# A change to a kernel

A Trainium2 kernel in raw Bass. Each change is traced through the code before it is run; then its result is given, and at the end why.

## The inputs

From the reference program:

~~~python
D_MODEL = 1024
BATCH = 1
SEQ = 128
DEPTH = 1
DEC_BATCH = 1
DEC_SEQ = 256
PAST_LEN = 128
GRID_W = 64
D_MIX = D_MODEL
D_RNN = D_MIX // 2
D_FOURIER = D_MIX - D_RNN
RNN_HEADS = 8
RNN_HEAD_DIM = D_RNN // RNN_HEADS
CONV_W = 4
CONV_LEFT = 2
RG_C = 8.0
FOURIER_GROUPS = 4
FOURIER_GROUP_DIM = D_FOURIER // FOURIER_GROUPS
D_IN = 2 * D_RNN + D_FOURIER
N_GROUPS = 4
EXPERTS_PER_GROUP = 4
N_EXPERTS = N_GROUPS * EXPERTS_PER_GROUP
TOP_K = 2
D_EXPERT = D_MODEL // 2
ALPHA = (2.0 * DEPTH) ** 0.25
BETA = (8.0 * DEPTH) ** -0.25
LN_EPS = 1e-5
N_MOD = 6
kernel_name = "hybrid_rglru_fnet_hmoe_flow_step"
~~~

The reference program's inputs, by name, type and shape:

~~~text
x_prompt: float32 [1, 128, 1024]
x_sample: float32 [1, 256, 1024]
state_rglru: float32 [1, 1, 2, 512]
c: float32 [1, 1024]
c_ctx: float32 [1024]
ln_in_g: float32 [1024]
ln_in_b: float32 [1024]
w_ada: float32 [1, 1024, 6144]
b_ada: float32 [1, 6144]
w_in: float32 [1, 1024, 1536]
conv_w: float32 [1, 4, 512]
conv_b: float32 [1, 512]
rg_wa: float32 [1, 2, 8, 64, 64]
rg_ba: float32 [1, 2, 512]
rg_wi: float32 [1, 2, 8, 64, 64]
rg_bi: float32 [1, 2, 512]
rg_lam: float32 [1, 2, 512]
fn_w: float32 [1, 4, 128, 128]
fn_b: float32 [1, 512]
w_out: float32 [1, 1024, 1024]
ln1_g: float32 [1, 1024]
ln1_b: float32 [1, 1024]
router_g_w: float32 [1, 1024, 4]
router_g_b: float32 [1, 4]
router_e_w: float32 [1, 1024, 16]
router_e_b: float32 [1, 16]
ex_w_gate: float32 [1, 16, 1024, 512]
ex_w_up: float32 [1, 16, 1024, 512]
ex_w_down: float32 [1, 16, 512, 1024]
ln2_g: float32 [1, 1024]
ln2_b: float32 [1, 1024]
~~~

## The kernel

This version passes the check below. Parts that the changes do not touch are left out, as marked.

~~~python
from contextlib import ExitStack
import numpy as np
import concourse.bass as bass
from concourse import mybir
F32 = mybir.dt.float32
F32R = mybir.dt.float32r
BF16 = mybir.dt.bfloat16
I32 = mybir.dt.int32
ALU = mybir.AluOpType
ACT = mybir.ActivationFunctionType
AX = mybir.AxisListType
P = 128
D = 1024
KD = D // P
# ... lines 15 to 21 left out
NE = 16
NG = 4
EPG = NE // NG
FE = D // 2
KF = FE // P
# ... lines 27 to 46 left out
G2_AT = NE - 3
BY_ROWS = 7
EMPTY = NSLOT + CAP
C_ID = 0
# ... lines 51 to 62 left out
SH1, SC1, G1, SH2, SC2, G2 = range(6)
# ... lines 64 to 93 left out
def build(nc, t):
    ctx = ExitStack()
    with ctx:
        def sem(name):
            return ctx.enter_context(nc.semaphore(name))
        def at(name, off, shape, dt=F32):
            return nc.alloc_sbuf_tensor_at(name, shape, dt, offset=off)
        base = (nc._sbuf_addr_for_side("left") + 31) // 32 * 32
        RB = UNIT * 4
        ring = [at(f"ring{s}", base + s * RB, [P, UNIT]) for s in range(RING)]
        o = base + RING * RB
        xn = at("xn", o, [P, NT, D])
        o += NT * D * 4
        place = [o]
        def keep(name, shape, dt=F32):
            n = int(np.prod(shape[1:])) * (2 if dt == BF16 else 4)
            n = (n + 31) // 32 * 32
            place[0] += n
            return at(name, place[0] - n, shape, dt)
        cst0 = place[0]
        cst = keep("cst", [P, NCONST])
        tri_ones = keep("tri_ones", [P, 2, P], BF16)
# ... lines 116 to 121 stand in the diff
        modT = keep("modT", [P, 6 * KD, 2])
        cols = keep("cols", [P, NA + NB])
        cond = keep("cond", [P, KD, 2])
        cmod = keep("cmod", [P, 2, KD, 2])
        bga = keep("bga", [P, 16])
        slotd = at("slotd", place[0], [P, 2, NT])
        ab = at("ab", place[0] + 32, [P, 2])
        spl = keep("spl", [P, 6, 8])
        stat = keep("stat", [P, NT, 16])
        selq = keep("selq", [P, 4], F32R)
        stin = keep("stin", [P, 16])
        small = keep("small", [P, 8])
        pw = keep("pw", [P, 2, NT])
        wk = keep("wk", [P, 2, NT])
        comb = keep("comb", [P, NT, NE])
        totoff = keep("totoff", [P, 2, NE])
        io = keep("io", [P, 1 + PASSES, NE])
        cnt = keep("cnt", [P, 1 + NE + PASSES * NE], I32)
        rowid = keep("rowid", [P, 2, NT], I32)
        wrow = keep("wrow", [P, 2, NT])
        wr = keep("wr", [P, KD, 32])
        rb = keep("rb", [P, NG + NE])
        lg = keep("lg", [P, NT, NG + NE])
        router0 = place[0]
# ... lines 146 to 149 left out
        stq = at("stq", place[0], [P, 24])
        rs = keep("rs", [P, 12, NT])
        seltmp = at("seltmp", router0, [P, TOK])
        A0 = place[0]
# ... lines 154 to 173 left out
        hTs = at("hTs", A0 + 38912, [P, KF, CAP])
# ... lines 175 to 187 left out
        g2r = at("g2r", rows0 + 4 * D * 4, [P, 2, D])
# ... lines 189 to 204 left out
        gtmp = at("gtmp", o, [P, 3, 4, W])
        pos = at("pos", o, [P, NT, D // 2])
        o += max(3 * 4 * W * 4, 2 * D * 4)
        xc = at("xc", o, [P, CR, W]); o += CR * W * 4
        xpad = at("xpad", o, [P, CR, XW + 1]); o += CR * (XW + 1) * 4
        lnin = at("lnin", A0, [P, 2, D])
        yfs = at("yfs", o, [P, CR, TOK])
        wbd = at("wbd", o, [P, 16, P]); o += 16 * P * 4
        assert o <= B0, (o, B0)
        rowA = at("rowA", B0 + 2 * RB, [P, P])
        rowB = at("rowB", B0 + 2 * RB + P * 4, [P, P])
        PS = ctx.enter_context(nc.psum_tensor("PS", [P, 8, 512], F32))
        s = {n: sem(n) for n in (
            "const_in iota_in rowA_in rowB_in lnin_in wbd_in smallw_in ln1_in ln2_in rtr_in cols_ps "
            "cols_sb cond_done zeroed ln_xhat xT_ps xT_sb mrow_sb modT_ps mod_sb h_done win_ps win_sb "
            "conv_done gate_ps gate_act rec_v mult_done q_done ta_done sq_done scan_done gelu_t gelu_th "
            "gelu_done yr_done mixed_ps mixed_sb z_ps z_sb f_ps yf_sb g1p_done row_ps row_sb mix_ps x1n "
            "x1_done mod2_done xh_ps ev_act ev_dve h2b_ps x1T_sb x1b_ps h2hi h2lo h2T_sb bg1_in part_ps lgT_sb lg_ps assign_done gap_done rank_ps route_done "
            "pos_pool p1_used state_done st_ps st_row st_out tri_done dve_step act_step pool_step "
            "pw_done selA_done sel_done prow_ps prow_sb disp_ps disp_sb tail0 io_done comb_done "
# ... lines 225 to 231 stand in the diff
        x_in = [sem(f"x_in{i}") for i in range(NT)]
        ring_in = [sem(f"ring_in{k}") for k in range(SLOTS)]
        def unit3(buf, n=512):
            return buf[:, :].rearrange("p (k n) -> p k n", n=n)
        def need(eng, name, value):
            if isinstance(value, int) and value <= 0:
                return
            eng.wait_ge(s[name], value)
        def p1_loaded(eng, u):
# ... lines 241 to 246 stand in the diff
        wout = t["w_out"][0].rearrange("(k p) n -> p k n", p=P)
        p1_units = ([(ada, SH1 * D), (ada, SC1 * D), (win, 0), (ada, SH1 * D + 512), (ada, SC1 * D + 512)]
                    + [(win, 1024), (win, 512)]
                    + [(ada, G1 * D), (ada, G1 * D + 512), (ada, SH2 * D), (ada, SH2 * D + 512),
                       (wout, 0), (ada, G2 * D + 512), (ada, SC2 * D), (ada, SC2 * D + 512),
                       (wout, 512), (ada, G2 * D)])
        WIN_UNIT = [2, 5, 6]
        CONSUMED = [0, 1, 3, 4, 2, 7, 8, 5, 9, 10, 6, 13, 14, 11, 15, 16, 12]
        ISSUED = [0, 1, 2, 3, 4, 5, 6, 7, 9, 10, 8, 13, 14, 11, 15, 16, 12]
        WOUT_UNIT = [11, 15]
        PIECES = [[(0, 0, 512), (1, 512, 512)], [(2, 0, 512), (3, 512, 512)], [(4, 0, 512), (5, 512, 256), (1, 768, 256)]]
        def consumed(u):
            return CONSUMED.index(u) + 1
        GATE_WITHIN = {5: 1, 6: 3, 7: 4, 8: 6}
        GATE_AFTER = {4: 0, 5: 2, 7: 5, 8: 7}
        ADA = [(SH1, 0), (SC1, 0), (SH1, 1), (SC1, 1), (G1, 0), (G1, 1), (SH2, 0), (SH2, 1), (SC2, 0), (SC2, 1),
               (G2, 0), (G2, 1)]
        ADA_UNIT = [0, 1, 3, 4, 7, 8, 9, 10, 13, 14, 16, 12]
        GA, GB, GG1, GD, GE = range(5)
        MEMBERS = [(0, 1), (2, 3), (4, 5), (6, 7, 8, 9), (10, 11)]
# ... lines 267 to 282 left out
        def unit(e, j):
            if j < 2:
                return j if e == 0 else 3 * e - 1 + j + (e == LAST)
            return min(3 * e + 4, NU - 1) if e != LAST - 1 else 3 * LAST - 1
        order = sorted((unit(e, j), e, j) for e in range(NE) for j in range(3))
# ... lines 288 to 291 left out
        def used(eng, v):
            need(eng, "unit_used", v + 1)
# ... lines 294 to 302 left out
        def overflow(eng, most, body, before=None, after=None):
# ... lines 304 to 332 left out
        def _(sp):
            for i in range(NT):
                tokens = t["x_prompt"][0] if i == 0 else t["x_sample"][0, (i - 1) * P:i * P]
                sp.dma_start(xn[:, i, :], tokens).then_inc(x_in[i], 16)
                for h in range(2):
                    src = t["pos"][2 * (i - 1) + h].partition_broadcast(HALF) if i else t["pos"]
# ... lines 339 to 358 left out
            for v, e, j in [order[v] for v in (2, 3, RING, 0, 4, 5, 1)] + order[SLOTS:]:
# ... lines 360 to 368 left out
                if v == 1:
                    sp.dma_start(slot_rows[:, :], t["empty"].partition_broadcast(EMPTY + 16)).then_inc(s["empty_in"], 16)
            sp.wait_ge(s["unit_used"], NU - SLOTS + 1)
            for r, n in enumerate(("ln2_g", "ln2_b")):
                sp.dma_start(ln2[:, r, :], t[n].partition_broadcast(P)).then_inc(s["ln2_in"], 16)
# ... lines 374 to 383 left out
            for i in range(NT):
                dst = t["y_prompt"][0] if i == 0 else t["y_sample"][0, (i - 1) * P:i * P]
                for n, (c0, w_) in enumerate(((0, D),) if i < NT - 1 else ((0, 512), (512, 512))):
                    sp.wait_ge(s["fin_done"], i + n + 1)
# ... lines 388 to 390 left out
        def _(act):
# ... lines 392 to 411 left out
            def ada_rows(g):
# ... lines 413 to 417 left out
                act.copy(mrow[:, :], PS[:, SUM_BANK[g], :]).then_inc(s["mrow_sb"], 1)
            def x_cols(i):
                if i == 0:
                    act.wait_ge(s["zeroed"], 3)
                for hf in range(2):
                    act.wait_ge(s["xT_ps"], 2 * i + hf + 1)
                    act.copy(hT[:, 4 * hf:4 * hf + 4, TC[i]:TC[i] + P],
# ... lines 425 to 464 left out
            for w in range(12):
                if w == 10:
                    act.wait_ge(s["state_done"], 8)
                    for r, n in enumerate(("ln_in_g", "ln_in_b")):
                        act.dma_start(lnin[:, r, :], t[n + "_row"].partition_broadcast(P)).then_inc(s["lnin_in"], 16)
                if w == 11:
                    act.dma_start(bg1[:, :], t["colsA"][A_BADA + G1 * KD:A_BADA + (G1 + 1) * KD, :]
                                  .rearrange("a b -> (a b)").partition_broadcast(P)).then_inc(s["bg1_in"], 16)
                if w == 4:
                    act.wait_ge(s["mixed_ps"], 1)
                    for h in range(2):
                        last = act.copy(mixed[:, :, h, :], PS[:, 6 + h, :].rearrange("p (g j) -> p g j", j=P))
# ... lines 477 to 487 left out
                if w < 4:
                    act.copy(xpad[:, c, 2:2 + W], src).then_inc(s["win_sb"], 1)
                elif w < 8:
                    act.copy(xf[:, c, :], src).then_inc(s["win_sb"], 1)
                else:
                    act.copy(gr[:, c, :], src).then_inc(s["win_sb"], 1)
# ... lines 494 to 497 left out
                if w >= 8:
                    act.wait_ge(s["z_ps"], c + 1)
                    act.copy(Z[:, c % 2, 0:2, :], PS[:, 6, :].rearrange("p (i n) -> p i n", n=256))
                    act.copy(Z[:, c % 2, 2, :], PS[:, 7, 0:256]).then_inc(s["z_sb"], 1)
# ... lines 502 to 504 left out
            act.copy(tri_ones[:, :, :], dft[:, F_TRI:].rearrange("p (a n) -> p a n", n=P)).then_inc(s["tri_done"], 1)
            act.wait_ge(s["yr_done"], CR)
            for k, n in enumerate(("ln1_g", "ln1_b")):
                act.dma_start(rows[:, 2 + k, :], t[n].partition_broadcast(P)).then_inc(s["ln1_in"], 16)
            ada_rows(GD)
            def h2_cols(i, ks):
                q = 1 if i else 0
                for k in ks:
                    if k % 4 == 0:
                        act.wait_ge(s["xh_ps"], 2 * i + k // 4 + 1)
                    last = act.activation(h2T[:, k, i * P:(i + 1) * P], PS[:, 2 * i + k // 4, (k % 4) * P:(k % 4 + 1) * P],
                                          ACT.Identity, bias=modT[:, SH2 * KD + k, q:q + 1],
                                          scale=modT[:, SC2 * KD + k, q:q + 1])
# ... lines 518 to 520 left out
            def h2_high(i):
                act.wait_ge(s["h2b_ps"], i + 1)
                act.copy(by_chunk(h2H[:, i, :]), by_row(token_ps(i))).then_inc(s["h2hi"], 1)
# ... lines 524 to 539 left out
            act.copy(lgT[:, 0:2 * P], PS[:, 0, 0:2 * P]).then_inc(s["lgT_sb"], 1)
# ... lines 541 to 546 left out
            act.copy(xn[:, NT - 1, :], PS[:, 4:6, :].rearrange("p a n -> p (a n)")).then_inc(s["x1_done"], 1)
            ada_rows(GE)
            def x_out(n):
# ... lines 550 to 552 left out
                act.copy(dst, PS[:, 4 + n % 4, 0:HS]).then_inc(s["disp_sb"], 1)
            act.wait_ge(s["x1n"], NT + 1)
            for n in range(2 * KD):
                if n == KD // 2:
                    act.wait_ge(s["prow_ps"], 1)
                    act.copy(Prow[:, :, :], PS[:, 0:2, 0:TOK]).then_inc(s["prow_sb"], 1)
# ... lines 559 to 566 left out
            def rows_out(e):
                used(act, unit(e, 2))
                need(act, "row_out", 32 * (e - 1))
# ... lines 570 to 574 left out
                def few():
                    act.copy(dst[:, 0:512], PS[:, 3, :]).then_inc(s["row_sb2"], 1)
                    act.wait_ge(s["row_sb2"], e + 1)
                    need(act, "row_out", 32 * e)
# ... lines 579 to 581 left out
                def many():
                    act.copy(dst[:, :], PS[:, 3:5, :].rearrange("p a n -> p (a n)")).then_inc(s["row_sb2"], 1)
                    act.wait_ge(s["row_sb2"], e + 1)
                    need(act, "row_out", 32 * e)
# ... lines 586 to 589 left out
            def x_in(e):
# ... lines 591 to 597 left out
                if e >= 3:
                    used(act, unit(e - 2, 1))
                def few():
                    act.copy(dst[:, 0:KD // 2, 0:HALF], xTa[:, :, bass.ds(off, HALF)])
                    act.copy(dst[:, KD // 2:, 0:HALF], xTb[:, :, bass.ds(off, HALF)]).then_inc(s["xs_ready"], 1)
                def many():
                    act.copy(dst[:, 0:KD // 2, :], xTa[:, :, bass.ds(off, CAP)])
                    act.copy(dst[:, KD // 2:, :], xTb[:, :, bass.ds(off, CAP)]).then_inc(s["xs_ready"], 1)
                fork(act, n, few, many)
            def gate_tanh(e):
                used(act, unit(e, 0))
                need(act, "hid_done", e)
# ... lines 610 to 613 left out
            def hid_out(e):
                act.wait_ge(s["ht_ps"], e + 1)
                if e:
                    used(act, unit(e - 1, 2))
                fork(act, counts[e],
                     lambda: act.copy(hTs[:, 0:2, :], PS[:, turn_bank(e), 0:2 * P].rearrange("p (c n) -> p c n", n=P))
                     .then_inc(s["hts_done"], 1),
                     lambda: act.copy(hTs[:, :, :], PS[:, turn_bank(e), :].rearrange("p (c n) -> p c n", n=P))
                     .then_inc(s["hts_done"], 1))
            def y_out(e):
                used(act, unit(e, 2))
                if e == BY_ROWS:
                    act.wait_ge(s["row_out"], 32 * BY_ROWS)
                need(act, "c_ps", NT * (e - BY_ROWS))
                need(act, "yl_done", e - BY_ROWS)
                dst = y_parts(e)[0]
                fork(act, counts[e],
                     lambda: act.copy(dst[:, 0:512], PS[:, 3, :]).then_inc(s["yh_done"], 1),
                     lambda: act.copy(dst[:, :], PS[:, 3:5, :].rearrange("p a n -> p (a n)")).then_inc(s["yh_done"], 1))
            counts[0] = tokens_of(act, 0)
# ... lines 634 to 658 stand in the diff
            hid_out(LAST)
            def again(k, pb, e):
                off = act.value_load(cnt[0:1, bass.ds(pb * NE + e + 1 + NE, 1)], min_val=0, max_val=NSLOT)
                act.wait_ge(s["ov_acc"], k * NT + 1)
                act.copy(xs[0][:, 0:KD // 2, :], xTa[:, :, bass.ds(off, CAP)])
                act.copy(xs[0][:, KD // 2:, :], xTb[:, :, bass.ds(off, CAP)]).then_inc(s["ov_xs"], 1)
                act.wait_ge(s["ov_g"], k + 1)
                act.activation(sg[:, :], PS[:, 0, :], ACT.Tanh, scale=0.5).then_inc(s["ov_sg"], 1)
                act.wait_ge(s["ov_ht"], k + 1)
                act.copy(hTs[:, :, :], PS[:, 2, :].rearrange("p (c n) -> p c n", n=P)).then_inc(s["ov_hts"], 1)
                act.wait_ge(s["ov_y"], k + 1)
                act.copy(yh[:, :], PS[:, 3:5, :].rearrange("p a n -> p (a n)")).then_inc(s["ov_yh"], 1)
            overflow(act, most, again)
            for i in range(NT):
                root(2 * NT + i)
        @block.vector
        def _(dve):
            n_step = [0]
            n_norm = [0]
            def step(ins):
# ... lines 679 to 738 left out
            def mod_out(g):
# ... lines 740 to 747 left out
                link(dve.tensor_tensor(
                    modT[:, base:base + gap * n_m, :].rearrange("p (m b) t -> p m b t", b=gap)[:, :, sub:sub + 4, :],
                    PS[:, bank, p0:p0 + 8 * n_m].rearrange("p (q m t) -> p m q t", m=n_m, t=2),
                    cols[:, A_BADA + base:A_BADA + base + gap * n_m].rearrange("p (m b) -> p m b", b=gap)
                    [:, :, sub:sub + 4].unsqueeze(3).broadcast_to([P, n_m, 4, 2]), ALU.add))
                dve.nop().then_inc(s["mod_sb"], 1)
            def modulate(hf):
# ... lines 755 to 758 left out
                gcol = cols[:, A_LNG + k0:A_LNG + k0 + 4].unsqueeze(2).broadcast_to([P, 4, 2])
                bcol = cols[:, A_LNB + k0:A_LNB + k0 + 4].unsqueeze(2).broadcast_to([P, 4, 2])
                link(dve.tensor_scalar(sc1, modT[:, SC1 * KD + k0:SC1 * KD + k0 + 4, :], 1.0, None, ALU.add))
                link(dve.tensor_tensor(sh1, sc1, bcol, ALU.mult))
                link(dve.tensor_tensor(sh1, sh1, modT[:, SH1 * KD + k0:SH1 * KD + k0 + 4, :], ALU.add))
# ... lines 764 to 842 left out
            def mod2():
                sc2 = modT[:, SC2 * KD:SC2 * KD + KD, :]
                sh2 = modT[:, SH2 * KD:SH2 * KD + KD, :]
                g1col = cols[:, A_L1G:A_L1G + KD].unsqueeze(2).broadcast_to([P, KD, 2])
                b1col = cols[:, A_L1B:A_L1B + KD].unsqueeze(2).broadcast_to([P, KD, 2])
# ... lines 848 to 884 left out
            for k in range(KD // 2, KD):
                last = dve.tensor_scalar(h2T[:, k, 2 * P:3 * P], PS[:, 5, (k % 4) * P:(k % 4 + 1) * P],
                                         modT[:, SC2 * KD + k, 1:2], modT[:, SH2 * KD + k, 1:2], ALU.mult, ALU.add)
# ... lines 888 to 893 left out
            link(dve.tensor_tensor(lg[:, :, :], PS[:, 0, TOK:TOK + NT * 20].rearrange("p (i n) -> p i n", n=20),
                                   rb[:, :].unsqueeze(1).broadcast_to([P, NT, 20]), ALU.add))
            gl, el = lg[:, :, 0:NG], lg[:, :, NG:]
            def wide(v, n):
                return v.unsqueeze(2).broadcast_to([P, NT, n])
            def first_max(x, code, oh, mx, tmp, top):
# ... lines 900 to 902 left out
                link(dve.tensor_tensor(tmp, x, mx.unsqueeze(len(lead)).broadcast_to(lead + [n]), ALU.is_equal))
# ... lines 904 to 906 left out
                cd = cd.broadcast_to(lead + [n])
                link(dve.tensor_tensor(tmp, tmp, cd, ALU.mult))
                link(dve.tensor_reduce(top, tmp, AX.X, ALU.max))
                link(dve.tensor_tensor(oh, cd, top.unsqueeze(len(lead)).broadcast_to(lead + [n]), ALU.is_equal))
# ... lines 911 to 920 left out
            og4 = og.unsqueeze(3).broadcast_to([P, NT, NG, EPG])
# ... lines 922 to 941 left out
            def pick(m):
                h, i = m // NT, m % NT
                need(dve, "sel_done", m - 1)
# ... lines 945 to 973 left out
                dve.tensor_scalar(io[:, q, :], io[:, q, :], -1.0, None, ALU.add).then_inc(s["io_done"], 1)
            far, inv = rs[:, 4:6, :], rs[:, 6:8, :]
            for j, oh in enumerate((oh1, oh2)):
                link(dve.tensor_tensor(rt[:, 6], oh, off.unsqueeze(1).broadcast_to([P, NT, NE]), ALU.mult))
                link(dve.tensor_reduce(far[:, j, :], rt[:, 6], AX.X, ALU.add))
            link(dve.tensor_tensor(far, pw[:, :, :], far, ALU.subtract))
            link(dve.tensor_scalar(far, far, float(CAP), None, ALU.is_ge))
            link(dve.tensor_scalar(inv, pw[:, :, :], totoff[:, 1, BY_ROWS:BY_ROWS + 1], None, ALU.is_ge))
            link(dve.tensor_tensor(inv, inv, far, ALU.max))
            way = rt[:, 6, 0, 0:2 * NT].rearrange("p (j i) -> p j i", j=2)
            link(dve.tensor_scalar(way, pw[:, :, :], -1.0, float(EMPTY), ALU.mult, ALU.add))
            link(dve.tensor_scalar(far, inv, -1.0, 1.0, ALU.mult, ALU.add))
            link(dve.tensor_tensor(inv, inv, way, ALU.mult))
            dve.tensor_tensor(rowid[:, :, :], pw[:, :, :], inv, ALU.add).then_inc(s["rowid_done"], 1)
            gaps, over, gap = mark5[:, :, 0:NG], mark5[:, :, NG:2 * NG], rs[:, 8, :]
            step(dve.tensor_tensor(over, gl, wide(mx0, NG), ALU.subtract))
            link(dve.tensor_tensor(gaps, mx2, mx1, ALU.subtract))
            link(dve.tensor_tensor(gaps, gaps, og, ALU.mult))
            link(dve.tensor_reduce(gap, gaps, AX.X, ALU.add))
            dve.nop().then_inc(s["gap_done"], 1)
# ... lines 994 to 999 stand in the diff
            link(dve.tensor_scalar(rs[:, 11, :], ratio, 1.0, None, ALU.add))
            link(dve.tensor_tensor(total, total, rs[:, 11, :], ALU.mult))
            link(dve.reciprocal(wk[:, 0, :], total))
            link(dve.tensor_tensor(wk[:, 1, :], wk[:, 0, :], ratio, ALU.mult))
            step(dve.tensor_tensor(wrow[:, :, :], wk[:, :, :], far, ALU.mult))
            step(dve.tensor_tensor(rt[:, 6], oh1, wide(wk[:, 0, :], NE), ALU.mult))
            link(dve.tensor_tensor(rt[:, 7], oh2, wide(wk[:, 1, :], NE), ALU.mult))
            dve.tensor_tensor(comb[:, :, :], rt[:, 6], rt[:, 7], ALU.add).then_inc(s["comb_done"], 1)
            counts = {}
            def silu(e):
                if e < LAST:
                    counts[e] = tokens_of(dve, e)
                dve.wait_ge(s["sg_done"], e + 1)
                fork(dve, counts[e],
                     lambda: dve.scalar_tensor_tensor(out=sg[:, 0:FE // 2], in0=sg[:, 0:FE // 2], scalar=1.0,
                                                      in1=PS[:, gate_bank(e), 0:FE // 2], op0=ALU.add, op1=ALU.mult)
                     .then_inc(s["silu_done"], 1),
                     lambda: dve.scalar_tensor_tensor(out=sg[:, :], in0=sg[:, :], scalar=1.0, in1=PS[:, gate_bank(e), :],
                                                      op0=ALU.add, op1=ALU.mult).then_inc(s["silu_done"], 1))
            def hid_part(bank, h):
# ... lines 1020 to 1024 left out
            def hidden(e):
                used(dve, unit(e, 1))
                dve.wait_ge(s["silu_done"], e + 1)
                need(dve, "ht_ps", e)
                fork(dve, counts[e], lambda: hid_part(up_bank(e), 0).then_inc(s["hid_done"], 1),
                     lambda: (hid_part(up_bank(e), 0), hid_part(up_bank(e), 1).then_inc(s["hid_done"], 1)))
            def choose(e):
# ... lines 1032 to 1037 left out
                need(dve, "selT_done", n)
                need(dve, "c_ps", NT * (n - 1))
# ... lines 1040 to 1057 left out
                dve.wait_ge(s["got_in"], 16 * (k + 1))
                dve.wait_ge(s["acc_done"], NT * k + i + 1)
                dve.scalar_tensor_tensor(out=y12[:, i, :], in0=stage[:, :], scalar=wrow[:, j, i:i + 1], in1=y12[:, i, :],
                                         op0=ALU.mult, op1=ALU.add).then_inc(s["sum_done"], 1)
            def gather(e, i):
                n = e - BY_ROWS
                dve.wait_ge(s["c_ps"], NT * n + i + 1)
                src, y = both(c_banks(e, i)), halves(y12[:, i, :])
                if n == 0:
                    dve.tensor_scalar(y, src, comb[:, i, e:e + 1], None, ALU.mult).then_inc(s["acc_done"], 1)
                else:
                    dve.wait_ge(s["acc_done"], NT * (n - 1) + i + 1)
                    need(dve, "sum_done", min(n, 2 * NT))
                    dve.scalar_tensor_tensor(out=y, in0=src, scalar=comb[:, i, e:e + 1], in1=y,
                                             op0=ALU.mult, op1=ALU.add).then_inc(s["acc_done"], 1)
            def settle(i):
                m = y12[:, i, :]
                dve.wait_ge(s["acc_done"], NT * (LAST - 1 - BY_ROWS) + i + 1)
                dve.wait_ge(s["sum_done"], 2 * NT)
                link(dve.tensor_tensor(m, m, g2r[:, 1, :], ALU.mult))
                dve.scalar_tensor_tensor(out=m, in0=xn[:, i, :], scalar=ALPHA, in1=m, op0=ALU.mult, op1=ALU.add)\
                    .then_inc(s["settle_done"], 1)
            def slot_marks():
                dve.wait_ge(s["st_out"], 16)
                dve.wait_ge(s["modT_ps"], COL_COUNT[GE])
                link(dve.tensor_scalar(slotd[:, :, :], pw[:, :, :], totoff[:, 1, LAST:], None, ALU.subtract))
                number = cst[:, C_IOTA:C_IOTA + P]
                for i in range(NT):
                    link(dve.tensor_scalar(selt[:, i, :], number, slotd[:, 0, i:i + 1], None, ALU.is_equal))
                    dve.scalar_tensor_tensor(out=selt[:, i, :], in0=number, scalar=slotd[:, 1, i:i + 1], in1=selt[:, i, :],
                                             op0=ALU.is_equal, op1=ALU.add).then_inc(s["slot_done"], 1)
            def slot_copy():
                counts[LAST] = tokens_of(dve, LAST)
                dve.wait_ge(s["slot_ps"], 1)
# ... lines 1092 to 1098 stand in the diff
                        r = slice(n * h, n * (h + 1)) if n < P else slice(0, P)
                        out = g2x[r, 0:512] if n < P else g2x[:, 512 * h:512 * (h + 1)]
                        dve.tensor_scalar(out, g2r[r, 1, 512 * h:512 * (h + 1)], ab[r, 0:1], None, ALU.mult)\
                            .then_inc(s["g2x_part"], 1)
                    for h in range(2):
                        r = slice(n * h, n * (h + 1)) if n < P else slice(0, P)
                        out = g2x[r, 0:512] if n < P else g2x[:, 512 * h:512 * (h + 1)]
                        dve.wait_ge(s["g2x_part"], 2)
                        dve.scalar_tensor_tensor(out=out, in0=g2r[r, 0, 512 * h:512 * (h + 1)], scalar=ab[r, 1:2], in1=out,
                                                 op0=ALU.mult, op1=ALU.add).then_inc(s["g2x_done"], 1)
                fork(dve, counts[LAST], lambda: rows_of(HALF), lambda: rows_of(P))
            def scale_last():
                used(dve, unit(LAST, 2))
                dve.wait_ge(s["g2x_done"], 2)
                fork(dve, counts[LAST],
                     lambda: dve.tensor_tensor(gz[:, 0:512], PS[:, 3, :], g2x[:, 0:512], ALU.mult).then_inc(s["z_done"], 1),
                     lambda: dve.tensor_tensor(gz[:, :], PS[:, 3:5, :].rearrange("p a n -> p (a n)"), g2x[:, :], ALU.mult)
                     .then_inc(s["z_done"], 1))
            most = most_of(dve)
            silu(0)
            hidden(0)
            for e in range(LAST - 1):
# ... lines 1121 to 1133 left out
                if e == G2_AT - 2:
# ... lines 1135 to 1152 left out
            def from_ps():
                dve.wait_ge(s["c_ps"], NT * (NE - BY_ROWS))
                for i in range(NT):
                    dve.tensor_copy(halves(y12[:, i, :]), both(REST[i])).then_inc(s["ov_back"], 1)
                dve.wait_ge(s["ov_back"], NT)
                dve.nop().then_inc(s["ov_acc"], 1)
            def to_ps():
                for i in range(NT):
                    dve.tensor_copy(both(REST[i]), halves(y12[:, i, :])).then_inc(s["ov_back"], 1)
                dve.wait_ge(s["ov_back"], 2 * NT)
            def again(k, pb, e):
# ... lines 1164 to 1178 left out
                for i in range(NT):
                    dve.wait_ge(s["ov_c"], k * NT + i + 1)
                    dve.wait_ge(s["ov_acc"], k * NT + i + 1)
                    dve.scalar_tensor_tensor(out=gsum[:, :], in0=PS[:, 5:7, :].rearrange("p a n -> p (a n)"),
                                             scalar=comb[:, i, bass.ds(e, 1)], in1=g2r[:, 1 if i else 0, :],
# ... lines 1184 to 1195 left out
            def spread(i):
# ... lines 1197 to 1202 left out
                for c0, n in ((0, D),) if i < NT - 1 else ((0, 512), (512, 512)):
                    dve.scalar_tensor_tensor(out=m[:, c0:c0 + n], in0=m[:, c0:c0 + n], scalar=st[:, 13:14],
                                             in1=ln2[:, 1, c0:c0 + n], op0=ALU.mult, op1=ALU.add).then_inc(s["fin_done"], 1)
# ... lines 1206 to 1212 left out
        def _(pool):
# ... lines 1214 to 1234 left out
                tg, g = xpad[:, c, 0:W], gr[:, c, :]
                pool.wait_ge(s["win_sb"], 8 + c + 1)
                link(pool.tensor_tensor(tg, g, g, ALU.mult))
                link(pool.tensor_scalar(tg, tg, 0.044715, 1.0, ALU.mult, ALU.add))
                pool.tensor_tensor(tg, tg, g, ALU.mult).then_inc(s["gelu_t"], 1)
                pool.wait_ge(s["gelu_th"], c + 1)
                link(pool.tensor_scalar(tg, tg, 1.0, None, ALU.add))
                pool.tensor_tensor(g, g, tg, ALU.mult).then_inc(s["gelu_done"], 1)
            pool.dma_start(wr[:, :, 0:NG], t["router_g_w"][0].rearrange("(k p) n -> p k n", p=P)).then_inc(s["rtr_in"], 16)
            pool.dma_start(wr[:, :, NG:NG + NE], t["router_e_w"][0].rearrange("(k p) n -> p k n", p=P)).then_inc(s["rtr_in"], 16)
            pool.dma_start(rb[:, 0:NG], t["router_g_b"].partition_broadcast(P)).then_inc(s["rtr_in"], 16)
            pool.dma_start(rb[:, NG:], t["router_e_b"].partition_broadcast(P)).then_inc(s["rtr_in"], 16)
            pool.wait_ge(s["ln1_in"], 32)
            for i in range(NT - 1):
                pool.wait_ge(s["xh_ps"], 2 * i + 2)
                link(pool.tensor_tensor(xn[:, i, :], xn[:, i, :], rows[:, 2, :], ALU.mult))
                pool.tensor_tensor(xn[:, i, :], xn[:, i, :], rows[:, 3, :], ALU.add).then_inc(s["x1_done"], 1)
            pool.wait_ge(s["sel_done"], 2 * NT)
            pool.wait_ge(s["x1_done"], NT)
            pool.memset(xTa[:, :, NSLOT:], 0.0)
# ... lines 1255 to 1261 stand in the diff
            pool.wait_ge(s["modT_ps"], COL_COUNT[GE])
            link(pool.memset(stage[:, :], 0.0))
            for k in range(2 * NT):
                need(pool, "sum_done", k)
                pool.indirect_dma_start(stage[:, :], None, slot_rows,
# ... lines 1267 to 1273 stand in the diff
        @block.tensor
        def _(pe):
            ident = cst[:, C_ID:C_ID + P]
            pe.wait_ge(s["const_in"], 16)
            pe.wait_ge(s["rowA_in"], 16)
            pe.transpose(PS[:, 7, 0:NA], rowA[0:NA, :], cst[0:NA, C_ID:C_ID + NA])
            pe.wait_ge(s["rowB_in"], 16)
            pe.transpose(PS[:, 7, NA:NA + NB], rowB[0:NB, :], cst[0:NB, C_ID:C_ID + NB]).then_inc(s["cols_ps"], 1)
            def ada_sums(n, ks=range(KD)):
                g = next(i for i, m in enumerate(MEMBERS) if n in m)
                m = n - MEMBERS[g][0]
                last = n == MEMBERS[g][-1]
                u = ADA_UNIT[n]
                if u in half_in:
                    pe.wait_ge(half_in[u], 16)
                else:
                    p1_loaded(pe, u)
                w = unit3(ring[(ADA_UNIT[n] + 1) % RING])
                if m == 0 and ks[0] == 0:
                    if g == GB:
# ... lines 1294 to 1316 left out
            def g1_row(q):
                pe.wait_ge(s["g1p_done"], 1)
                for h in range(2):
                    for part in range(2):
                        mm = pe.matmul(PS[:, 2 + 4 * q + h, :], selq[:, 2 * h + q:2 * h + q + 1].broadcast_to([P, P]),
                                       g1p[:, part, :], start=(part == 0), stop=(part == 1))
                mm.then_inc(s["row_ps"], 1)
            def x_cols(i):
                pe.wait_ge(s["ln_xhat"], i + 1)
                for k in range(KD):
                    mm = pe.transpose(PS[:, 2 * i + k // 4, (k % 4) * P:(k % 4 + 1) * P], xn[:, i, k * P:(k + 1) * P], ident)
# ... lines 1328 to 1384 left out
            def pos_dft(g):
# ... lines 1386 to 1388 left out
                need(pe, "yf_sb", g)
# ... lines 1390 to 1399 left out
            def mix_weights():
                pe.wait_ge(s["smallw_in"], 32)
                pe.wait_ge(s["mod_sb"], 2)
# ... lines 1403 to 1431 left out
            def x1_cols(i):
                for k in range(KD):
# ... lines 1434 to 1438 left out
                    mm = pe.transpose(PS[:, 2 * i + k // 4, (k % 4) * P:(k % 4 + 1) * P], xn[:, i, k * P:(k + 1) * P], ident)
# ... lines 1440 to 1471 left out
            def back(i):
                for k in range(KD):
                    mm = pe.transpose(PS[:, BACK[i] + k // 4, (k % 4) * P:(k % 4 + 1) * P], h2T[:, k, i * P:(i + 1) * P], ident)
# ... lines 1475 to 1479 left out
            pe.wait_ge(s["mod_sb"], 3)
# ... lines 1481 to 1495 left out
            for k in range(KD):
                mm = pe.transpose(PS[:, 4 + k // 4, (k % 4) * P:(k % 4 + 1) * P], tmp2[:, 1, k * P:(k + 1) * P], ident)
# ... lines 1498 to 1525 left out
                    mm.then_inc(s["disp_ps"], 1)
            pe.wait_ge(s["pw_done"], 1)
            pe.wait_ge(s["mrow_sb"], 5)
            for q in range(2):
                for i in range(NT):
                    mm = pe.matmul(PS[:, q, i * P:(i + 1) * P], pw[:, q, i:i + 1].broadcast_to([P, P]), ident,
                                   start=True, stop=True)
            mm.then_inc(s["prow_ps"], 1)
            pe.wait_ge(s["h2lo"], 2)
            pe.wait_ge(s["x1_done"], NT)
            for i in range(NT):
                for n in range(4):
                    dispatch(n, (i,))
            counts = {}
            for n in range(4, 2 * KD):
                if n == 2 * KD - 3:
                    pe.wait_ge(s["route_done"], 1)
                    counts[0] = tokens_of(pe, 0)
                dispatch(n)
                if n == KD:
                    pe.wait_ge(s["prow_sb"], 1)
# ... lines 1547 to 1552 stand in the diff
                    need(pe, "silu_done", e)
                    if 0 < e < LAST:
                        counts[e] = tokens_of(pe, e)
                    if e:
                        pe.wait_ge(s["xs_ready"], e)
                    else:
# ... lines 1559 to 1564 stand in the diff
                w = weights(v)
                def x(k, n):
                    if e:
                        return xs[e % 2][:, k, 0:n]
                    return (xTa if k < KD // 2 else xTb)[:, k % (KD // 2), 0:n]
                bank = up_bank(e) if j else gate_bank(e)
                def few():
                    for k in ks:
                        for h in range(2):
                            mm = pe.matmul(PS[HALF * h:HALF * (h + 1), bank, 0:FE // 2], x(k, HALF),
                                           w[:, k, h * (FE // 2):(h + 1) * (FE // 2)], start=(k == 0), stop=(k == KD - 1))
                    if ks[-1] == KD - 1:
                        mm.then_inc(s["unit_used"], 1)
                def many():
                    for k in ks:
                        mm = pe.matmul(PS[:, bank, :], x(k, CAP), w[:, k, :], start=(k == 0), stop=(k == KD - 1))
                    if ks[-1] == KD - 1:
                        mm.then_inc(s["unit_used"], 1)
                fork(pe, counts[e], few, many)
            def turn(e):
                pe.wait_ge(s["hid_done"], e + 1)
                need(pe, "hts_done", e)
                if e == 0:
                    pe.wait_ge(s["prow_sb"], 1)
                def tiles(n):
                    for c in range(n):
                        mm = pe.transpose(PS[:, turn_bank(e), c * P:(c + 1) * P], hid[:, c * P:(c + 1) * P], ident)
                    mm.then_inc(s["ht_ps"], 1)
                fork(pe, counts[e], lambda: tiles(2), lambda: tiles(4))
            def project_out(e):
                v = unit(e, 2)
                pe.wait_ge(s["hts_done"], e + 1)
                if e <= BY_ROWS:
                    need(pe, "row_sb2", e)
# ... lines 1599 to 1603 left out
                def few():
                    for f in range(KF):
                        x = hTs[:, f % 2, HALF * (f // 2):HALF * (f // 2 + 1)]
                        for h in range(2):
                            mm = pe.matmul(PS[HALF * h:HALF * (h + 1), 3, :], x, w[:, f, h * 512:(h + 1) * 512],
                                           start=(f == 0), stop=(f == KF - 1))
                    mm.then_inc(s["unit_used"], 1)
                def many():
                    for f in range(KF):
                        for h in range(2):
                            mm = pe.matmul(PS[:, 3 + h, :], hTs[:, f, :], w[:, f, h * 512:(h + 1) * 512],
                                           start=(f == 0), stop=(f == KF - 1))
                    mm.then_inc(s["unit_used"], 1)
                fork(pe, counts[e], few, many)
            def combine(e, i):
# ... lines 1619 to 1623 left out
                if e < LAST - 2:
                    need(pe, "acc_done", NT * n + i)
# ... lines 1626 to 1643 left out
            def combine_last(i):
                if i == 0:
                    pe.wait_ge(s["z_done"], 1)
                    pe.wait_ge(s["selT_done"], NE - BY_ROWS)
                m = selT[LAST % 2][:, i * P:(i + 1) * P].bitcast(F32)
                def few():
                    for h in range(2):
                        mm = pe.matmul(PS[:, REST[i][h], :], m[HALF * h:HALF * (h + 1), :], gz[HALF * h:HALF * (h + 1), 0:512],
                                       start=False, stop=True)
                    mm.then_inc(s["c_ps"], 1)
                def many():
                    for h in range(2):
                        mm = pe.matmul(PS[:, REST[i][h], :], m, gz[:, h * 512:(h + 1) * 512], start=False, stop=True)
                    mm.then_inc(s["c_ps"], 1)
                fork(pe, counts[LAST], few, many)
            def rest(i):
                if i == 0:
                    pe.wait_ge(s["pool_settled"], 1)
                    pe.wait_ge(s["acc_done"], NT * (LAST - 1 - BY_ROWS) + 2)
                else:
                    pe.wait_ge(s["settle_done"], i)
                    pe.wait_ge(s["z_done"], 1)
                for h in range(2):
                    pe.matmul(PS[:, REST[i][h], :], ident, y12[:, i, 512 * h:512 * (h + 1)], start=True, stop=False)
            def slot_weights():
# ... lines 1669 to 1675 stand in the diff
                            for i in of:
                                mm = pe.matmul(PS[n * h:n * (h + 1), 7, q:q + 1], selt[:, i, 0:n], comb[:, i, LAST:],
# ... lines 1678 to 1690 stand in the diff
            for e in range(LAST - 1):
# ... lines 1692 to 1712 stand in the diff
            combine(LAST - 2, 1)
            project_out(LAST - 1)
            combine(LAST - 2, 2)
            pe.wait_ge(s["ab_sb"], 1)
            project_in(LAST, 0)
            combine(LAST - 1, 0)
            combine(LAST - 1, 1)
            project_in(LAST, 1)
            combine(LAST - 1, 2)
            turn(LAST)
            rest(0)
            project_out(LAST)
            for i in range(NT):
                if i:
                    rest(i)
                combine_last(i)
            def again(k, pb, e):
                pe.wait_ge(s["ov_xs"], k + 1)
                pe.wait_ge(s["ov_in"], k * 48 + 48)
                for j in range(2):
# ... lines 1733 to 1737 left out
                for c in range(KF):
                    mm = pe.transpose(PS[:, 2, c * P:(c + 1) * P], hid[:, c * P:(c + 1) * P], ident)
# ... lines 1740 to 1742 left out
                for f in range(KF):
                    for h in range(2):
                        mm = pe.matmul(PS[:, 3 + h, :], hTs[:, f, :], w[:, f, h * 512:(h + 1) * 512],
                                       start=(f == 0), stop=(f == KF - 1))
# ... lines 1747 to 1761 left out
def kernel(**inputs):
# ... lines 1763 to 1775 left out
    t = {n: nc.dram_tensor("in_" + n, a.shape, mybir.dt.from_np(a.dtype), kind="ExternalInput").ap()
         for n, a in arrays.items()}
    outs = {"y_prompt": (1, SEQ, D), "y_sample": (1, LAT, D), "new_state": (8, P)}
    for n, shape in outs.items():
        t[n] = nc.dram_tensor("out_" + n, shape, F32, kind="ExternalOutput").ap()
# ... lines 1781 to 1783 left out
~~~

## The check

Each version is built for the chip and then run in the instruction-level simulator with its race detector on. The run must end, and the outputs must be finite and agree with the reference within bounds. A version can fail by a data race, a semaphore race, a deadlock, NaN or inf, wrong values, a read of memory that it has not written, or a refusal by the build. The simulator fills memory that was never written with NaN and refuses most reads of bytes that still belong to an earlier tile. The race detector takes semaphore waits and drains, with what follows from them, as order. Queue order serves between TensorE's matmuls and transposes, except in the row-tile case below; on another engine it does not order a compute instruction's write after an earlier compute instruction's read, whatever the distance. It also counts as data races, when nothing orders them, two engines on one PSUM bank and 32-partition quadrant, reads included; two matmuls from different row tiles of one tiling mode into one bank and quadrant; and two Pool instructions in which different Q7 cores both read or both write the same 16 partitions, the cores being counted from each operand's start partition. A wait on an engine's compute instruction covers its earlier compute instructions. Most reads of SBUF or PSUM bytes last written under another tensor's name are refused, padding included.

## Change 1, to the kernel above

~~~diff
--- before.py
+++ after.py
@@ -116,6 +116,7 @@
         marks16 = keep("marks16", [P, NT, NE], BF16)
         before16 = keep("before16", [P, NT, NE], BF16)
         strow = at("strow", place[0], [P, P])
+        g2row = at("g2row", place[0] + P * 4, [P, 2, P])
         mrow = keep("mrow", [P, 512])
         cond32 = keep("cond32", [P, KD, 38])
         mod0 = place[0]
@@ -225,7 +226,7 @@
             "unit_used xs_ready sg_done silu_done hid_done ht_ps hts_done yh_done yl_done selA2 selT_done "
             "c_ps acc_done main_done ov_in ov_xs ov_g ov_u ov_sg ov_silu ov_hid ov_ht ov_hts ov_y ov_yh "
             "ov_yl ov_selA ov_sel ov_c ov_part ov_acc "
-            "g2_ps g2_sb slot_done slot_ps ab_sb g2x_part g2x_done z_done pool_settled settle_done ov_back fin_done "
+            "g2_ps g2_row g2_out g2_in slot_done slot_ps ab_sb g2x_part g2x_done z_done pool_settled settle_done ov_back fin_done "
             "out_done var_done root_done rowid_done empty_in row_sb2 row_out got_in sum_done").split()}
         pos_in = [sem(f"pos_in{i}") for i in range(NT)]
         half_in = {u: sem(f"half_in{u}") for u in (1, 2)}
@@ -241,6 +242,7 @@
             slot = (u + 1) % RING
             eng.wait_ge(ring_in[slot], 16 * ((u + 1) // RING + (slot > 0)))
         slot_rows = nc.dram_tensor("slot_rows", (EMPTY + 16, D), F32).ap()
+        g2_rows = nc.dram_tensor("g2_rows", (2, D), F32).ap()
         block = ctx.enter_context(nc.Block())
         ada = t["w_ada"][0].rearrange("(k p) n -> p k n", p=P)
         win = t["w_in"][0].rearrange("(k p) n -> p k n", p=P)
@@ -634,25 +636,19 @@
             offs[0] = act.value_load(cnt[0:1, 1 + NE:2 + NE], min_val=0, max_val=NSLOT)
             x_in(1)
             gate_tanh(0)
-            def g2_copy(n):
-                if n == 0:
-                    used(act, unit(NE - 2, 0))
-                act.wait_ge(s["g2_ps"], n + 1)
-                act.copy(g2r[:, n // 2, (n % 2) * 512:(n % 2 + 1) * 512], PS[:, 7, :]).then_inc(s["g2_sb"], 1)
+            def g2_load():
+                used(act, unit(NE - 2, 0))
+                act.wait_ge(s["g2_out"], 16)
+                for q in range(2):
+                    act.dma_start(g2r[:, q, :], g2_rows[q].partition_broadcast(P)).then_inc(s["g2_in"], 16)
             most = most_of(act)
             for e in range(LAST - 1):
                 gate_tanh(e + 1)
                 if e == G2_AT:
-                    g2_copy(0)
+                    g2_load()
                 hid_out(e)
-                if e == G2_AT:
-                    g2_copy(1)
                 x_in(e + 2)
-                if e == G2_AT:
-                    g2_copy(2)
                 (rows_out if e < BY_ROWS else y_out)(e)
-                if e == G2_AT:
-                    g2_copy(3)
             hid_out(LAST - 1)
             y_out(LAST - 1)
             gate_tanh(LAST)
@@ -994,6 +990,8 @@
             dve.wait_ge(s["st_ps"], 1)
             mod_out(GE)
             dve.tensor_copy(strow[0:8, :], PS[0:8, 1, 0:P]).then_inc(s["st_row"], 1)
+            dve.wait_ge(s["g2_ps"], 1)
+            dve.tensor_copy(g2row[0:KD, :, :], PS[0:KD, 1, P:3 * P].rearrange("k (q p) -> k q p", p=P)).then_inc(s["g2_row"], 1)
             dve.wait_ge(s["pos_pool"], 2)
             total, ratio = rs[:, 10, :], rs[:, 9, :]
             link(dve.tensor_reduce(total, mark5[:, :, 2 * NG:3 * NG], AX.X, ALU.add))
@@ -1092,7 +1090,7 @@
                 dve.tensor_copy(ab[:, :], PS[:, 7, 0:2]).then_inc(s["ab_sb"], 1)
             def slot_gates():
                 dve.wait_ge(s["ab_sb"], 1)
-                dve.wait_ge(s["g2_sb"], 4)
+                dve.wait_ge(s["g2_in"], 32)
                 used(dve, unit(LAST - 1, 1))
                 def rows_of(n):
                     for h in range(2):
@@ -1255,7 +1253,10 @@
             pool.memset(xTb[:, :, NSLOT:], 0.0).then_inc(s["tail0"], 1)
             pool.wait_ge(s["st_row"], 1)
             pool.dma_start(t["new_state"], strow[0:2 * CR, :]).then_inc(s["st_out"], 16)
+            pool.wait_ge(s["g2_row"], 1)
+            pool.dma_start(g2_rows.rearrange("q (k p) -> k q p", p=P), g2row[0:KD, :, :]).then_inc(s["g2_out"], 16)
             pool.wait_ge(s["st_out"], 16)
+            pool.wait_ge(s["g2_out"], 16)
             link(pool.tensor_scalar(xn[:, 0, :], xn[:, 0, :], ALPHA, None, ALU.mult))
             pool.wait_ge(s["rowid_done"], 1)
             pool.wait_ge(s["row_out"], 32 * BY_ROWS)
@@ -1267,7 +1268,7 @@
                                         bass.IndirectOffsetOnAxis(ap=rowid[:, k % 2, k // 2:k // 2 + 1], axis=0),
                                         bounds_check=EMPTY - 1, oob_is_err=False)\
                     .then_inc(s["got_in"], 16)
-            pool.wait_ge(s["g2_sb"], 4)
+            pool.wait_ge(s["g2_in"], 32)
             pool.wait_ge(s["acc_done"], NT * (LAST - 1 - BY_ROWS) + 1)
             link(pool.tensor_tensor(y12[:, 0, :], y12[:, 0, :], g2r[:, 0, :], ALU.mult))
             pool.tensor_tensor(y12[:, 0, :], y12[:, 0, :], xn[:, 0, :], ALU.add).then_inc(s["pool_settled"], 1)
@@ -1547,6 +1548,11 @@
                     ada_cols(GE)
                     pe.wait_ge(s["state_done"], 8)
                     pe.transpose(PS[0:8, 1, 0:P], stin[:, 0:8], ident).then_inc(s["st_ps"], 1)
+                if n == KD + 2:
+                    pe.wait_ge(s["mod_sb"], 4)
+                    for q in range(2):
+                        mm = pe.transpose(PS[0:KD, 1, (1 + q) * P:(2 + q) * P], modT[:, G2 * KD:(G2 + 1) * KD, q], ident)
+                    mm.then_inc(s["g2_ps"], 1)
             def project_in(e, j, ks=range(KD)):
                 v = unit(e, j)
                 if j == 0:
@@ -1559,6 +1565,7 @@
                         pe.wait_ge(s["disp_sb"], KD)
                         pe.wait_ge(s["mod_sb"], 4)
                         pe.wait_ge(s["st_row"], 1)
+                        pe.wait_ge(s["g2_row"], 1)
                 else:
                     need(pe, "hid_done", e)
                 loaded(pe, v)
@@ -1669,7 +1676,6 @@
                 counts[LAST] = tokens_of(pe, LAST)
                 pe.wait_ge(s["comb_done"], 1)
                 pe.wait_ge(s["slot_done"], NT)
-                pe.wait_ge(s["g2_sb"], 4)
                 def tiles(n):
                     for h in range(P // n):
                         for q, of in enumerate(((1, 2), (0,))):
@@ -1678,13 +1684,6 @@
                                                start=(i == of[0]), stop=(i == of[-1]))
                     mm.then_inc(s["slot_ps"], 1)
                 fork(pe, counts[LAST], lambda: tiles(HALF), lambda: tiles(P))
-            def g2_row(n):
-                need(pe, "g2_sb", n)
-                for k in range(KF):
-                    mm = pe.matmul(PS[:, 7, k * P:(k + 1) * P],
-                                   modT[:, G2 * KD + 4 * (n % 2) + k, n // 2:n // 2 + 1].broadcast_to([P, P]), ident,
-                                   start=True, stop=True)
-                mm.then_inc(s["g2_ps"], 1)
             project_in(0, 0)
             project_in(0, 1)
             most = most_of(pe)
@@ -1692,21 +1691,13 @@
                 project_in(e + 1, 0)
                 if e > BY_ROWS:
                     combine(e - 1, 0)
-                if e == G2_AT:
-                    g2_row(0)
                 turn(e)
-                if e == G2_AT:
-                    g2_row(1)
                 project_in(e + 1, 1)
                 if e > BY_ROWS:
                     combine(e - 1, 1)
-                if e == G2_AT:
-                    g2_row(2)
                 project_out(e)
                 if e > BY_ROWS:
                     combine(e - 1, 2)
-                if e == G2_AT:
-                    g2_row(3)
             turn(LAST - 1)
             combine(LAST - 2, 0)
             slot_weights()
~~~

### Trace

**Step 1. Hunks in order.**
- 116: `g2row`, [P, 2, P] F32, at `place[0] + P * 4`, over bytes 512 to 1535 of `mrow`.
- 225: semaphore `g2_sb` gives way to `g2_row`, `g2_out`, `g2_in`.
- 241: DRAM scratch `g2_rows` (2, 1024).
- 634: four ACT copies from bank 7 into `g2r` give way to `g2_load`, two broadcast DMAs at e == 13.
- 994: DVE copies PS[0:8, 1, 128:384] to `g2row` after the `strow` copy.
- 1092: `slot_gates` waits `g2_in` 32.
- 1255: Pool stores `g2row` to `g2_rows`, then waits for it.
- 1267: Pool waits `g2_in` 32.
- 1547: PE at n == KD + 2 transposes modT's G2 columns into bank 1.
- 1559: `project_in(0, 0)` waits `g2_row` 1.
- 1669, 1678, 1692: a PE wait, the function `g2_row`, and its four calls go.

**Step 2. Overlay of `g2row` on `mrow`.** `mrow` takes 2048 bytes at `place[0]`. `strow` takes 0 to 511 and `g2row` takes 512 to 1535, so those two are disjoint. `mrow` is last written by `ada_rows(GE)` and read by the PE in `ada_cols(GE)`. The DVE write of `g2row` follows `dve.wait_ge(s["g2_ps"], 1)`, whose increment is a PE instruction issued after `ada_cols(GE)`, and TensorE instructions complete in order. The write after read is therefore ordered. Partitions 0 to 7 are written under the name `g2row` and the same 0 to 7 are read by the DMA, so no foreign bytes are read.

**Step 3. Operand rules for the transposes.** For q = 0 and 1, the input `modT[:, G2 * KD:(G2 + 1) * KD, q]` is [128, 8] with a step of 2 elements. The output is PS[0:8, 1, 128:256], then PS[0:8, 1, 256:384], within one 2 KiB bank. Identity is [128, 128]. All fp32; this is legal. The transposes may clear the bank's written bits, but nothing accumulates there at that time in the printed lines.

**Step 4. Is modT's G2 part complete at the read?** The PE waits `mod_sb` 4. Printed waits use 2 in `mix_weights`, 3 after the x1 part and 4 before `project_in(0, 0)`. G1 goes through `g1p` and `bg1` rather than modT, which fits four `mod_out` calls (GA, GB, GD, GE). The first lines of `mod_out` are left out, so the count is consistent rather than proved. On that reading G2 is written when `mod_sb` reaches 4.

**Step 5. Who else is in bank 1 while the transposes write?** The PE sequence is:
- n = 8: `ada_cols(GE)`, then `pe.transpose(PS[0:8, 1, 0:P], stin[:, 0:8], ident).then_inc(s["st_ps"], 1)`.
- n = 9: dispatch.
- n = 10: dispatch, `pe.wait_ge(s["mod_sb"], 4)`, two transposes into PS[0:8, 1, 128:384], `g2_ps` to 1.

The DVE sequence is:
- `dve.wait_ge(s["st_ps"], 1)`.
- `mod_out(GE)`, ending in `dve.nop().then_inc(s["mod_sb"], 1)`, which makes 4.
- `dve.tensor_copy(strow[0:8, :], PS[0:8, 1, 0:P]).then_inc(s["st_row"], 1)`.
- wait `g2_ps` 1, then the `g2row` copy.

The `strow` copy comes after the increment to 4. Reaching 4 releases the PE, and the `strow` copy may then be about to start or in progress. The columns differ: 0:128 read, 128:384 written. The bank is the same, 1, and so is the quadrant, partitions 0 to 31. The Trainium skill's page on PSUM states that a TensorE write and a VectorE read on one bank and quadrant collide even at disjoint columns, and that protection must be by bank and quadrant.

**Step 6. Can another wait order the pair?** The right one would be `st_row` 1 before the transposes. The printed `pe.wait_ge(s["st_row"], 1)` stands in `project_in(0, 0)`, after n = 15. `g2_ps` orders only the later `g2row` copy after the transposes, not the `strow` copy before them. Between `st_ps` and n == KD + 2 only dispatch(9) and dispatch(10) run. Their lines are partly left out; the visible partner of their banks is ACT's `disp_sb`, which says nothing about the DVE's `strow` copy. If `mod_sb` 4 were an earlier group's count, the wait would be weaker still. So the pair is unordered on the printed lines, in either direction.

**Step 7. Deadlock at the new wait.** The PE at n = 10 needs the DVE at `mod_out(GE)`. The DVE needs `st_ps`, issued at n = 8, and the routing results before it; no printed DVE wait ahead of `mod_out(GE)` names a dispatch beyond n = 10. Then `g2_ps`, `g2_row`, Pool's DMA and `g2_out` follow in line. ACT asks for `g2_out` only at e = 13. No cycle shows.

**Step 8. The DRAM trip.** `g2_rows.rearrange("q (k p) -> k q p", p=P)` has shape (8, 2, 128), matching `g2row[0:KD, :, :]`; element (k, q, p) lands at row q, column 128k + p, which is the feature order of modT. ACT waits `g2_out` 16 before its loads. Both loads increment `g2_in`, and both readers wait for the full 32, so sharing that semaphore is harmless. `used(act, unit(NE - 2, 0))` still precedes the `g2r` write, as it preceded the first copy.

**Step 9. Removed waits.** `slot_weights` lost `g2_sb` 4, which kept bank 7 from ACT's copies; those copies are gone too. `g2_row(n)` and its bank 7 writes left together with their partner, so no orphaned wait remains. `slot_marks` waits `st_out` 16, not `g2_out`; if `selt` lies over `g2row` and no other wait orders the two, that would be a further race, but the placement of `selt` is left out.

**Step 10. Weighing.** The addresses, shapes, DRAM layout and counts hold. The fault is the PE transposes of G2 into bank 1, quadrant 0, against the DVE's `strow` read of the same bank and quadrant: `mod_sb` 4 fires one instruction too early to cover that read. It is met long before the expert loop, and its values would probably be right, so the detector should be what reports it. The forecast is a data race by PSUM bank conflict.

Verdict before the run: it fails with a data race (chance of passing: 5 in 100).

### Result

The version failed with a data race.

~~~text
PsumBankConflict: PSUM bank conflict (core 0): DVE READ(PS) and the earlier PE WRITE(PS) both use PSUM bank 1, partitions 0-31, and nothing orders them: the earlier instruction is PE instruction #523 and engine DVE is only synchronized with PE instructions through #509.
Prior Instruction I-4155 :  PE Matmult out=[dt.float32@PS_set+768:[[4096, 8], [1, 128]]] in=[dt.float32@cst_56_set:[[988, 128], [1, 128]], dt.float32@modT_64_set+81:[[96, 128], [2, 8]]] start_tensor_calc=True stop_tensor_calc=True is_transpose=True tile_size=(128, 32) tile_position=(0, 0)  update:S[g2_ps]++1
Current Instruction I-2436 : DVE TensorCopy out=[dt.float32@strow_60_set:[[128, 8], [1, 128]]] in=[dt.float32@PS_set+512:[[4096, 8], [1, 128]]]  update:S[st_row]++1
~~~

## Trying a fix

Steps 5 and 6 found this: PE #523, the second G2 transpose (`g2_ps`, PS+768), meets the DVE `strow` read (PS+512, `st_row`) in bank 1, partitions 0-31. `mod_sb` 4 precedes that read; `st_row` 1 follows it. As a precaution over step 9's likely overlap, `g2_out` goes into `slot_marks`.

~~~diff
--- before.py
+++ after.py
@@ -1078,4 +1078,5 @@
             def slot_marks():
                 dve.wait_ge(s["st_out"], 16)
+                dve.wait_ge(s["g2_out"], 16)
                 dve.wait_ge(s["modT_ps"], COL_COUNT[GE])
                 link(dve.tensor_scalar(slotd[:, :, :], pw[:, :, :], totoff[:, 1, LAST:], None, ALU.subtract))
@@ -1551,4 +1552,5 @@
                 if n == KD + 2:
                     pe.wait_ge(s["mod_sb"], 4)
+                    pe.wait_ge(s["st_row"], 1)
                     for q in range(2):
                         mm = pe.transpose(PS[0:KD, 1, (1 + q) * P:(2 + q) * P], modT[:, G2 * KD:(G2 + 1) * KD, q], ident)
~~~

The `strow` copy completes before either transpose starts, and the DVE reaches that copy without needing `g2_ps`, so the new PE wait closes no cycle. In `slot_marks` the wait asks for one store that Pool issues after `g2_row`, which the DVE has then already raised. The remaining risk is a hidden fault around bank 7 or `g2r`, whose left-out users cannot be checked; passing is the likelier outcome. Chance of passing: 83 in 100.

The patched version passed the check.

The run confirms that the patched version passes this check, and it was not run on a chip. The `st_row` wait cures the reported race by holding the PE, its later dispatches included, until the `strow` copy is done; `mod_sb` 4 beside it is now implied. The `g2_out` hunk guesses at where `selt` lies, which is left out; no run tested it alone.

## Why change 1 failed

The deciding rule, from the Trainium skill's PSUM page, is that accesses of two engines to one PSUM bank and 32-partition quadrant must be ordered. Before the change, `st_row` 1 in `project_in(0, 0)` was the printed guard of the `strow` read, and the new transposes run ahead of it.

A chip would meet the fault when the two accesses overlap: the PSUM page reports `PSUM_COLLISION`, status 1004, and wrong data for colliding readers. `strow` feeds `new_state`.

The trace in hindsight. The forecast was right. Step 5 decided it, and step 6 closed the escape; the message confirms both.

Step 10's "its values would probably be right" was a guess about the simulator that no run shows, and it does not hold for colliding reads on a chip.

Step 4 rested on left-out `mod_out` lines, and step 6 partly on left-out dispatch lines; the result settles the latter, since nothing orders the pair. Step 9's conditional doubt over `selt` rested on its unseen placement and stays unsettled: the failing run stopped at another fault, and the patched version passed with a wait added there. Step 7's finding of no cycle is borne out by the patched version, which ran to the end with a later wait at the same place.

To carry over. When a change adds an access to a PSUM bank and 32-partition quadrant that another engine also reads or writes, check that one of the two accesses is ordered after the other has completed, directly or through a chain of waits. A wait raised by an instruction just before the other access does not order the pair, and separate columns of the bank do not help.
